# A change to a kernel

A Trainium2 kernel in raw Bass. Each change is traced through the code before it is run; then its result is given, and at the end why.

## The inputs

From the reference program:

~~~python
D_MODEL = 2048
BATCH = 1
SEQ = 128
DEPTH = 1
DEC_BATCH = 1
DEC_SEQ = 256
PAST_LEN = 128
GRID_W = 64
HEAD_DIM = 128
D_MIX = D_MODEL
D_ATTN = D_MIX // 2
D_CONV = D_MIX - D_ATTN
N_HEADS = D_ATTN // HEAD_DIM
N_KV_HEADS = 2
GQA_GROUP = N_HEADS // N_KV_HEADS
D_KV = N_KV_HEADS * HEAD_DIM
CONV_WIDTH = 3
N_EXPERTS = 16
EC_CAPACITY_FACTOR = 2
D_FF_EXPERT = D_MODEL // 2
Q_BLOCK = 128
ROPE_THETA = 10000.0
RMS_EPS = 1e-6
D_IN_PROJ = D_ATTN + 2 * D_KV + 3 * D_CONV
N_MOD = 6
kernel_name = "hybrid_attn_shortconv_ec_moe_dit_step"
_drawn_inputs = setup_inputs
def setup_inputs(seed: int = 0) -> dict:
    key = jax.random.key(seed)
    ks = jax.random.split(key, 24)
    f32 = jnp.float32
    nrm = lambda k, shape, s: jax.random.normal(k, shape, f32) * s
    d_in_s = D_MODEL ** -0.5
    return {
        "x_prompt": nrm(ks[0], (BATCH, SEQ, D_MODEL), 1.0),
        "x_sample": nrm(ks[1], (DEC_BATCH, DEC_SEQ, D_MODEL), 1.0),
        "cache_k": nrm(ks[2], (DEC_BATCH, DEPTH, PAST_LEN, N_KV_HEADS, HEAD_DIM), 1.0),
        "cache_v": nrm(ks[3], (DEC_BATCH, DEPTH, PAST_LEN, N_KV_HEADS, HEAD_DIM), 1.0),
        "c": nrm(ks[4], (DEC_BATCH, D_MODEL), 1.0),
        "c_ctx": nrm(ks[5], (D_MODEL,), 1.0),
        "w_ada": nrm(ks[6], (DEPTH, D_MODEL, N_MOD * D_MODEL), 0.5 * d_in_s),
        "b_ada": nrm(ks[7], (DEPTH, N_MOD * D_MODEL), 0.02),
        "g_norm1": 1.0 + nrm(ks[8], (DEPTH, D_MODEL), 0.02),
        "w_in": nrm(ks[9], (DEPTH, D_MODEL, D_IN_PROJ), d_in_s),
        "g_q": 1.0 + nrm(ks[10], (DEPTH, HEAD_DIM), 0.02),
        "g_k": 1.0 + nrm(ks[11], (DEPTH, HEAD_DIM), 0.02),
        "conv_w": nrm(ks[12], (DEPTH, CONV_WIDTH, D_CONV), CONV_WIDTH ** -0.5),
        "g_attn_out": 1.0 + nrm(ks[13], (DEPTH, D_ATTN), 0.02),
        "g_conv_out": 1.0 + nrm(ks[14], (DEPTH, D_CONV), 0.02),
        "w_out": nrm(ks[15], (DEPTH, D_MIX, D_MODEL), D_MIX ** -0.5),
        "g_norm2": 1.0 + nrm(ks[16], (DEPTH, D_MODEL), 0.02),
        "w_router": nrm(ks[17], (DEPTH, D_MODEL, N_EXPERTS), d_in_s),
        "w_gate": nrm(ks[18], (DEPTH, N_EXPERTS, D_MODEL, D_FF_EXPERT), d_in_s),
        "w_up": nrm(ks[19], (DEPTH, N_EXPERTS, D_MODEL, D_FF_EXPERT), d_in_s),
        "w_down": nrm(ks[20], (DEPTH, N_EXPERTS, D_FF_EXPERT, D_MODEL), D_FF_EXPERT ** -0.5),
    }
def setup_inputs(seed=0):
    import zlib
    import numpy as np
    out = dict(_drawn_inputs(seed))
    spreads = {}
    factors = {'g_norm1': 2.997, 'g_q': 8.0, 'g_attn_out': 8.0, 'g_conv_out': 8.0, 'g_norm2': 8.0}
    for name, (base, spread) in spreads.items():
        noise = np.random.default_rng([zlib.crc32(name.encode()), seed]).standard_normal(out[name].shape)
        drawn = base * np.exp(spread * noise) if base else spread * noise
        out[name] = __import__('jax').numpy.asarray(drawn.astype(out[name].dtype))
    for name, factor in factors.items():
        out[name] = (out[name] * factor).astype(out[name].dtype)
    return out
~~~

## The kernel

This version passes the check below. Parts that the changes do not touch are left out, as marked.

~~~python
from contextlib import ExitStack
import numpy as np
import concourse.bass as bass
from concourse import mybir
F32 = mybir.dt.float32
F32R = mybir.dt.float32r
ALU = mybir.AluOpType
ACT = mybir.ActivationFunctionType
AX_X = mybir.AxisListType.X
P = 128
D = 2048
KC = D // P
T_CTX, T_LAT = 128, 256
T = T_CTX + T_LAT
NT = T // P
HD = 128
NH, NKV = 8, 2
GROUP = NH // NKV
D_ATTN = NH * HD
D_CONV = D - D_ATTN
# ... lines 21 to 23 left out
N_MOD = 6
NE = 16
FF = D // 2
FC = FF // P
CAP_CTX, CAP_LAT = 2 * T_CTX // NE, 2 * T_LAT // NE
CAP = CAP_CTX + CAP_LAT
PAIRS = NE // 2
ES = 64
PW = 2 * ES
assert CAP <= ES
GRID_W = 64
EPS = 1e-6
SCALE = HD ** -0.5
SLOT = 4096
BLK = 512
UC = 256
UNIT = 8 * UC
RAW = 3
# ... lines 42 to 47 stand in the diff
C_ALL = C_IOTA + ES
V_C, V_CTX, V_G1, V_G2, V_GA, V_GC, V_TAP = 0, 16, 32, 48, 64, 72, 80
V_ALL = V_TAP + 3 * CCH
MATS = [("g", 0), ("u", 0), ("g", 1), ("d", 0), ("u", 1), ("d", 1)]
PER_PAIR = 4 * len(MATS)
RING = 8
FIRST_BANKS = [1, 2, 5, 6]
LAST_BANKS = [2, 3, 0, 1]
ORDER = [4, 5, 6, 0, 2, 3, 7, 1]
def build(nc, x_prompt, x_sample, cache_k, cache_v, c, c_ctx, w_ada, b_ada, g_norm1, w_in, g_q, g_k, conv_w,
          g_attn_out, g_conv_out, w_out, g_norm2, w_router, w_gate, w_up, w_down, consts,
          y_prompt, y_sample, state_k, state_v):
    with ExitStack() as ctx:
        def sb(name, shape):
            return ctx.enter_context(nc.sbuf_tensor(name, shape, F32))
        def sem(name):
            return ctx.enter_context(nc.semaphore(name))
# ... lines 65 to 88 left out
        xT = res[:, :].rearrange("p (k t) -> p k t", k=KC)
        hT = hid[:, :].rearrange("p (k t) -> p k t", k=KC)
        mixT = mix[:, :].rearrange("p (k t) -> p k t", k=KC)
        x_rows = mix[:, :].rearrange("p (n d) -> p n d", n=NT)
        h2_rows = x_rows
# ... lines 94 to 124 left out
        ssum = [late[:, 2 * T:3 * T], late[:, 3 * T:4 * T]]
        mod_rows = [late[:, 4 * T:4 * T + BANK], kv_flat[:, 0:BANK]]
        ada_buf = [ring[:, 7, 0:D], ring[:, 7, D:2 * D]]
        sq2, ssum2 = sq, ssum[0]
        rt = ring[:, 1, :]
        rstd2 = rt[:, 0:T]
        affT, work, mask, rank = (rt[0:NE, n * T:(n + 1) * T] for n in (1, 2, 3, 4))
        lg = rt[:, 5 * T:5 * T + NT * NE].rearrange("p (n e) -> p n e", n=NT)
        r_small = rt[:, 5 * T + 64:5 * T + 64 + 16]
        lg_parts = rt[:, 6 * T:7 * T]
        top8 = rt[0:NE, 5 * T + 96:5 * T + 96 + 8]
        ident = sb("ident", [P, P])
        iota = sb("iota", [P, ES])
        early = sb("early", [P, 32 * KC + KC * NE + P + 256])
        cond = early[:, 0:32 * KC].rearrange("p (k n) -> p k n", k=KC)
        wr = early[:, 32 * KC:32 * KC + KC * NE].rearrange("p (k e) -> p k e", k=KC)
        ones = early[:, 32 * KC + KC * NE:32 * KC + KC * NE + P]
# ... lines 142 to 147 stand in the diff
        gain = sb("gain", [P, 2, KC, 2])
        stat = sb("stat", [P, 32])
        slotP = sb("slotP", [P, 6 * PAIRS])
        affP = sb("affP", [P, 6 * PAIRS])
        moe_at = [0]
        def moe_piece(n):
            moe_at[0] += n
            assert moe_at[0] <= KC * T
            return hid[:, moe_at[0] - n:moe_at[0]]
# ... lines 157 to 162 left out
        bank = [psum[:, i, :] for i in range(8)]
        small_in, cache_in, wr_in = sem("small_in"), sem("cache_in"), sem("wr_in")
        x_in = [sem(f"x_in{n}") for n in range(NT)]
        w_landed = [sem(f"w_landed{n}") for n in range(4)]
        w_used = sem("w_used")
        raw_landed = [sem(f"raw_landed{n}") for n in range(RAW)]
        hi_ready, lo_ready, unit_used = sem("hi_ready"), sem("lo_ready"), sem("unit_used")
        h_hi, h_parts_ready = sem("h_hi"), sem("h_parts_ready")
        normed, mix_hi = sem("normed"), sem("mix_hi")
        ada_landed = [sem("ada_landed0"), sem("ada_landed1")]
        ada_free = sem("ada_free")
        moe_landed = [sem(f"moe_landed{n}") for n in range(RING)]
        moe_used = sem("moe_used")
        vec_turned, vec_ready, cond_ready = sem("vec_turned"), sem("vec_ready"), sem("cond_ready")
        x_turned, x_out_dve, x_out_act = sem("x_turned"), sem("x_out_dve"), sem("x_out_act")
        sq_ready, sq_added, sums_done = sem("sq_ready"), sem("sq_added"), sem("sums_done")
        var_ready, std_ready = sem("var_ready"), sem("std_ready")
        gains_ready, mod_rows_out, mod_turned, mod_read = sem("gains_ready"), sem("mod_rows_out"), sem("mod_turned"), sem("mod_read")
        h_dve, h_act = sem("h_dve"), sem("h_act")
        qkv_acc, qkv_out = sem("qkv_acc"), sem("qkv_out")
        conv_acc, conv_out = sem("conv_acc"), sem("conv_out")
        qk_ready, qk_turned, qkT_ready = sem("qk_ready"), sem("qk_turned"), sem("qkT_ready")
        score_done, max_ready, exp_done, prob_ready = sem("score_done"), sem("max_ready"), sem("exp_done"), sem("prob_ready")
        prob_turned, probT_ready, o_done, o_out = sem("prob_turned"), sem("probT_ready"), sem("o_done"), sem("o_out")
        osq_ready, osq_added = sem("osq_ready"), sem("osq_added")
        csq_ready, csq_added = sem("csq_ready"), sem("csq_added")
# ... lines 189 to 195 stand in the diff
        pick_ready, gathered, xs_dve, xs_act = sem("pick_ready"), sem("gathered"), sem("xs_dve"), sem("xs_act")
        give_ready, give_turned, giveT_ready = sem("give_ready"), sem("give_turned"), sem("giveT_ready")
        sil_ready, act_ready, act_turned, actT_ready = sem("sil_ready"), sem("act_ready"), sem("act_turned"), sem("actT_ready")
        y_out, y_last, sent, added = sem("y_out"), sem("y_last"), sem("sent"), sem("added")
        last_turned, last_out = sem("last_turned"), sem("last_out")
        dve_chain = sem("dve_chain")
        state_out, y_stored = sem("state_out"), sem("y_stored")
        ada_rows = w_ada[0]
        in_rows = w_in[0].rearrange("(k p) n -> p k n", p=P)
# ... lines 205 to 213 left out
        U_OUT = 2 * D // UC
# ... lines 215 to 219 left out
        class Chain:
            def __init__(self, eng, s):
                self.eng, self.s, self.n = eng, s, 0
            def link(self, ins):
                self.n += 1
                ins.then_inc(self.s, 1)
                self.eng.wait_ge(self.s, self.n)
        block = ctx.enter_context(nc.Block())
        @block.sync
        def _(sp):
            for n in range(NT):
                src = x_prompt[0] if n == 0 else x_sample[0, (n - 1) * P:n * P, :]
                sp.dma_start(x_rows[:, n, :], src).then_inc(x_in[n], 16)
            sp.wait_ge(small_in, 16 * 11)
            for n in range(4):
                sp.dma_start(ring[:, n, :], ada_rows[n * P:(n + 1) * P, 0:SLOT]).then_inc(w_landed[n], 16)
            with sp.Fori(1, N_ADA1 // 4) as i:
                for n in range(4):
                    sp.wait_ge(w_used, 4 * i + (n - 3))
                    sp.dma_start(ring[:, n, :], ada_rows[bass.ds(i * 4 * P + n * P, P), 0:SLOT]).then_inc(w_landed[n], 16)
            def unit_load(u, src, half, col, more=0):
                if u >= RAW:
                    sp.wait_ge(lo_ready, more + (u - RAW + 1))
                elif u == RAW - 1:
                    sp.wait_ge(w_used, N_ADA1 - 2)
                elif u == 0:
                    sp.wait_ge(w_used, N_ADA1 - 3)
                sp.dma_start(raw_unit(u).rearrange("p (k n) -> p k n", n=UC), src[:, 8 * half:8 * half + 8, bass.ds(col, UC)])\
# ... lines 248 to 250 left out
            with sp.Fori(0, D_CONV // UC) as i:
                for j in range(6):
                    unit_load(U_QKV + j, in_rows, j % 2, i * UC + (o_u, o_c, o_b)[j // 2], 6 * i)
            for j, (b, half) in enumerate(OUT_UNITS):
                unit_load(U_QKV + U_CONV + j, out_rows, half, b * UC)
            def expert_load(pair, q):
# ... lines 257 to 259 left out
                if what == "d":
                    src = down_rows[bass.ds(pair * 2 * FF + e * FF, FF), part * BLK:(part + 1) * BLK].rearrange("(k p) n -> p k n", p=P)
                    dst = dst.rearrange("p (k n) -> p k n", n=BLK)
                else:
                    src = (gate_rows if what == "g" else up_rows)[bass.ds(pair * 2 * D + e * D + part * 512, 512), :]\
                        .rearrange("(k p) n -> p k n", p=P)
                    dst = dst.rearrange("p (k n) -> p k n", k=4)
                sp.dma_start(dst, src).then_inc(moe_landed[slot], 16)
            sp.wait_ge(unit_used, U_QKV + U_CONV)
            for q in range(RING):
                if ORDER[q] == 7:
                    sp.wait_ge(ada_free, 2 + 64)
                if ORDER[q] == 0:
                    sp.wait_ge(lo_ready, U_ALL)
# ... lines 274 to 282 stand in the diff
                    sp.wait_ge(moe_used, PER_PAIR * i + (j + 1))
                    expert_load(i + (j + RING) // PER_PAIR, (j + RING) % PER_PAIR)
            for j in range(PER_PAIR - RING):
                sp.wait_ge(moe_used, PER_PAIR * (PAIRS - 1) + j + 1)
                expert_load(PAIRS - 1, j + RING)
            for q in range(4):
                cols = slice(q * BLK, (q + 1) * BLK)
                sp.wait_ge(last_out, NT * (q + 1))
                sp.dma_start(y_prompt[0, :, cols], y_rows[:, 0, cols]).then_inc(y_stored, 16)
                sp.dma_start(y_sample[0, :, cols].rearrange("(n p) d -> p n d", p=P), y_rows[:, 1:NT, cols]).then_inc(y_stored, 16)
            sp.wait_ge(y_stored, 16 * 8)
        @block.gpsimd
        def _(pool):
            nc.gpsimd.memset(ones, 1.0).then_inc(ada_free, 1)
            nc.gpsimd.memset(cond, 0.0).then_inc(ada_free, 1)
            for m in range(2, N_MOD):
                with pool.Fori(0, KC // 2) as i:
                    for j in range(2):
# ... lines 301 to 306 stand in the diff
                return nc.tensor.matmul(out, lhsT, rhs, start=start, stop=stop, skip_group_check=True)
            pe.wait_ge(small_in, 16 * 11)
            nc.tensor.transpose(bank[1][:, 0:V_ALL], vec_rows, ident[0:V_ALL, 0:V_ALL])
            nc.tensor.transpose(bank[2][:, 0:N_MOD * KC], bias_rows, ident[0:N_MOD * KC, 0:N_MOD * KC]).then_inc(vec_turned, 1)
            def turn_groups(groups, src, banks, done, free):
                for g in groups:
                    free(g)
                    for j in range(4):
                        last = nc.tensor.transpose(banks[g % len(banks)][:, j * P:(j + 1) * P], src(g, j), ident[:, :])
                    last.then_inc(done, 1)
# ... lines 317 to 321 left out
            turn_groups(range(12), lambda g, j: x_rows[:, g // 4, (g % 4 * 4 + j) * P:(g % 4 * 4 + j + 1) * P],
                        bank[4:8], x_turned, x_free)
            def ada(out, k, weights, first):
                for j in range(4):
                    last = mm(out[32 * j:32 * j + 32, :], cond[:, k, :], weights[:, j * BLK:(j + 1) * BLK], first, k == KC - 1)
# ... lines 327 to 332 left out
            for k in range(N_ADA1):
                pe.wait_ge(w_landed[k % 4], 16 * (k // 4 + 1))
                for m in range(2):
                    last = ada(bank[m], k, ring[:, k % 4, m * D:(m + 1) * D], k == 0)
                last.then_inc(w_used, 1)
                if k == 4:
                    pe.wait_ge(ada_free, 2)
                    pe.wait_ge(sq_added, KC)
                    mm(bank[3][:, 0:T], ones, ssum1, True, True).then_inc(sums_done, 1)
            for m in range(2):
                pe.wait_ge(mod_rows_out, m + 1)
                turn_mod(bank[2 + m], mod_rows[m])
            def event(n):
                m, k = 2 + n // (KC + 1), n % (KC + 1)
                if k < KC:
                    t = KC * (m - 2) + k
                    if k == 0 and m > 2:
                        pe.wait_ge(mod_read, m)
                    pe.wait_ge(ada_landed[t % 2], 16 * (t // 2 + 1))
                    ada(bank[0], k, ada_buf[t % 2], k == 0).then_inc(ada_free, 1)
                else:
                    pe.wait_ge(mod_rows_out, m + 1)
                    turn_mod(bank[0], mod_rows[0])
            THREE = ((0, 0), (0, 1), (1, 0))
            def weights_tile(u, kk, j, part):
                return w_part(u, part)[:, kk * UC + j * P:kk * UC + (j + 1) * P]
            events = 0
            for u in range(U_QKV):
                b, half = u // 2, u % 2
                pe.wait_ge(lo_ready, u + 1)
                for kk in range(8):
                    k = 8 * half + kk
                    if b == 0:
                        pe.wait_ge(h_parts_ready, k + 1)
                    for t in range(NT):
                        if k == 0 and b >= 2:
                            pe.wait_ge(qkv_out, NT * (b - 2) + t + 1)
                        for wp, hh in THREE:
                            last = mm(bank[1 + NT * (b % 2) + t][:, 0:UC], hp[:, hh, k, t * P:(t + 1) * P],
                                      w_part(u, wp)[:, kk * UC:(kk + 1) * UC], k == 0 and wp + hh == 0, k == KC - 1 and wp == 1)
                        if k == KC - 1 and t < NT - 1:
                            last.then_inc(qkv_acc, 1)
                    if kk == 7:
                        last.then_inc(unit_used, 1)
                    if kk in (2, 6):
                        event(events)
# ... lines 379 to 420 left out
            def values(n):
# ... lines 422 to 426 left out
                for j, vj in enumerate(v):
                    last = mm(bank[7][:, 0:w], vj, probT[:, j, 0:w], j == 0, j == len(v) - 1)
                last.then_inc(o_done, 1)
            def half_chunk(u, j, half, values, ready=None, out=None):
                out = out or 1 + j
                for kk in range(8):
                    k = 8 * half + kk
                    if ready:
                        pe.wait_ge(ready, k + 1)
                    for wp, hh in THREE:
                        last = mm(bank[out][:, 0:T], weights_tile(u, kk, j, wp), values(hh, k),
                                  k == 0 and wp + hh == 0, k == KC - 1 and wp == 1)
                return last
            for s in range(U_CONV):
                u, g = U_QKV + s, s // 2 * 2
                pe.wait_ge(lo_ready, u + 1)
                for j in range(2):
# ... lines 444 to 452 left out
                    if events < EVENTS_FRONT:
                        event(events)
# ... lines 455 to 463 left out
                if s == 21:
                    pe.wait_ge(osq_added, 2 * NH)
                    mm(bank[3][:, 0:T], ones, ssum[0], True, True).then_inc(sums_done, 1)
            def mixed(hh, k):
                return ap[:, hh, k, :] if k < AC else cp[:, hh, k - AC, :]
            for n in range(4):
# ... lines 470 to 472 left out
                for j in range(2):
# ... lines 474 to 480 left out
                    if n == 0 and j == 0:
                        pe.wait_ge(csq_added, CCH)
                        mm(bank[4][:, 0:T], ones, ssum[1], True, True).then_inc(sums_done, 1)
# ... lines 484 to 493 left out
                        elif half:
                            last.then_inc(out_acc, 1)
            with pe.Fori(0, 3) as i:
                out_block(2, 2 * i)
                out_block(3, 2 * i)
            pe.wait_ge(sq2_added, KC - 2)
            mm(bank[3][:, 0:T], ones, ssum2, True, False)
            pe.wait_ge(sq2_ready, KC - 1)
# ... lines 502 to 537 stand in the diff
            for t in range(NT):
                last = nc.tensor.transpose(bank[4][:, t * NE:(t + 1) * NE], rank[:, t * P:(t + 1) * P], ident[0:NE, 0:NE])
            last.then_inc(rank_turned, 1)
            def gather_quarter(q):
                for kk in range(4):
                    k = 4 * q + kk
                    for t in range(NT):
                        last = mm(bank[4 + q][:, kk * PW:(kk + 1) * PW], h2_rows[:, t, k * P:(k + 1) * P],
                                  pick[:, t * PW:(t + 1) * PW], t == 0, t == NT - 1)
# ... lines 547 to 551 left out
            def send_chunk(k, b):
                n, o = k // 2 % 2, k // 4 * UC + k % 2 * P
                mm(bank[b][:, 0:T], y_sb[n][:, o:o + P], giveT[n], True, True).then_inc(sent, 1)
            def up_or_gate(slot, what, e, part):
                for kk in range(4):
                    k = 4 * part + kk
                    for half in range(2):
                        off = kk * FF + half * BLK
                        last = mm(bank[0 if what == "g" else 1][ES * half:ES * half + ES, :],
                                  xs[:, k, e * ES:(e + 1) * ES], ring[:, slot, off:off + BLK], k == 0, k == KC - 1)
                return last
            def down(slot, e, part, out):
                for f in range(FC):
                    rows = actT[:, (f % 4) * P + (f // 4) * ES:(f % 4) * P + (f // 4 + 1) * ES]
                    for half in range(2):
                        off = (2 * f + half) * UC
                        row = ES * (half ^ e)
                        last = mm(out[row:row + ES, :], rows, ring[:, slot, off:off + UC], f == 0, f == FC - 1)
# ... lines 570 to 579 left out
            def round_of(i, first=False, last_pair=False):
                for q in range(PER_PAIR):
# ... lines 582 to 590 left out
                    if first and q < 4:
                        for quarter in ([0, 1], [2], [3], [])[q]:
                            gather_quarter(quarter)
                        if q == 0:
                            pe.wait_ge(mod_rows_out, N_MOD)
# ... lines 596 to 616 left out
                    if q == 7:
                        if not first:
                            pe.wait_ge(y_out, 2 * i)
                        else:
                            pe.wait_ge(mod_read, N_MOD)
# ... lines 622 to 649 left out
            pe.wait_ge(rows_out, 12)
# ... lines 651 to 657 left out
        def _(act_e):
            a = act_e
            def copy(out, in_):
                return nc.scalar.activation(out, in_, ACT.Copy)
            a.dma_start(ident[:, :], consts[:, C_ID:C_ID + P]).then_inc(small_in, 16)
            a.dma_start(rope, consts[:, C_ROPE:C_ROPE + 256]).then_inc(small_in, 16)
# ... lines 664 to 670 left out
            a.wait_ge(ada_free, 2)
            nc.scalar.activation(cond[:, :, 0], vecT[:, V_CTX:V_CTX + KC], ACT.Silu)
            nc.scalar.activation(cond[:, :, 1], vecT[:, V_C:V_C + KC], ACT.Silu).then_inc(cond_ready, 1)
            for g in range(1, 12, 2):
                a.wait_ge(x_turned, g + 1)
                t, kk = g // 4, g % 4 * 4
# ... lines 677 to 680 left out
            for k in range(KC):
                if k >= 2:
                    a.wait_ge(sq_added, k - 1)
                nc.scalar.activation(sq1[k % 2], xT[:, k, :], ACT.Square).then_inc(sq_ready, 1)
# ... lines 685 to 690 left out
            def hi_part(u):
# ... lines 692 to 694 left out
                copy(w_part(u, 0), raw_unit(u)).then_inc(hi_ready, 1)
            a.wait_ge(w_used, N_ADA1 - 1)
            hi_part(0)
            a.wait_ge(gains_ready, 1)
            for k in range(1, KC, 2):
                for n, (lo, hi) in enumerate(COLS):
                    last = nc.scalar.activation(xhatT[:, k, lo:hi], xhatT[:, k, lo:hi], ACT.Identity,
                                                scale=gain[:, 0, k, n:n + 1], bias=mod3[:, k, n:n + 1])
                last.then_inc(h_act, 1)
                a.wait_ge(h_dve, k // 2 + 1)
                copy(hp[:, 0, k - 1, :], xhatT[:, k - 1, :]).then_inc(h_hi, 1)
                a.wait_ge(h_act, k // 2 + 1)
                copy(hp[:, 0, k, :], xhatT[:, k, :]).then_inc(h_hi, 1)
# ... lines 708 to 713 left out
            a.dma_start(wr, w_router[0].rearrange("(k p) e -> p k e", p=P)).then_inc(wr_in, 16)
            for u in range(U_QKV):
# ... lines 716 to 719 left out
                if u % 2:
                    b = u // 2
                    for t in range(NT):
# ... lines 723 to 727 left out
                        copy(dst, bank[1 + NT * (b % 2) + t][:, 0:UC]).then_inc(qkv_out, 1)
# ... lines 729 to 733 left out
            for s in range(U_CONV + 1):
# ... lines 735 to 740 left out
                if 0 <= s - 1 < NT:
                    t = s - 1
                    a.wait_ge(qk_turned, t + 1)
                    copy(qT[:, 0:4, t * P:(t + 1) * P], bank[5][:, :].rearrange("p (h t) -> p h t", h=4))
                    copy(qT[:, 4:8, t * P:(t + 1) * P], bank[6][:, :].rearrange("p (h t) -> p h t", h=4))
                    if t == 0:
                        copy(kT[:, :, P:2 * P], bank[7][:, 2 * P:4 * P].rearrange("p (h t) -> p h t", h=2))
                    at_col = 0 if t == 0 else (1 + t) * P
                    copy(kT[:, :, at_col:at_col + P], bank[7][:, 0:2 * P].rearrange("p (h t) -> p h t", h=2))\
                        .then_inc(qkT_ready, 1)
                n = s - 4
                if 0 <= n < 2 * NH:
# ... lines 753 to 756 left out
                    for i in range(tiles):
                        last = nc.scalar.activation(prob[:, i, 0:nk * P], bank[3 + i][:, 0:nk * P], ACT.Exp,
                                                    scale=SCALE, bias=stat[:, 12 + i:13 + i], accum_out=stat[:, 14 + i:15 + i])
                    last.then_inc(exp_done, 1)
                n = s - 5
                if 0 <= n < 2 * NH:
# ... lines 763 to 765 left out
                    if n < NH:
                        last = copy(probT[:, 0, 0:P], bank[5][:, 0:P])
                    else:
                        copy(probT[:, 0:2, :], bank[5][:, :].rearrange("p (j t) -> p j t", j=2))
                        last = copy(probT[:, 2, :], bank[6][:, 0:T_LAT])
                    last.then_inc(probT_ready, 1)
                n = s - 6
                if 0 <= n < 2 * NH:
                    lo, hi = COLS[0 if n < NH else 1]
# ... lines 775 to 777 left out
                    nc.scalar.activation(sq[0][:, lo:hi], mixT[:, n % NH, lo:hi], ACT.Square).then_inc(osq_ready, 1)
# ... lines 779 to 781 left out
                if s == 22:
                    root(ssum[0])
                    a.wait_ge(state_out, 32)
                    for k in range(AC):
                        a.wait_ge(normed, k + 1)
                        copy(ap[:, 0, k, :], mixT[:, k, :]).then_inc(mix_hi, 1)
            root(ssum[1])
            for k in range(CCH):
# ... lines 790 to 792 left out
                copy(cp[:, 0, k, :], mixT[:, AC + k, :]).then_inc(mix_hi, 1)
                if k == 1:
                    hi_part(U_QKV + U_CONV + 2)
            def sq2_chunk(c):
                a.wait_ge(x1_ready, c + 1)
                if c >= 2:
                    a.wait_ge(sq2_added, c - 1)
                nc.scalar.activation(sq2[c % 2], xT[:, c, :], ACT.Square).then_inc(sq2_ready, 1)
            for s in range(1, U_OUT + 1):
                if 1 < s < U_OUT - 1:
                    hi_part(U_QKV + U_CONV + s + 1)
                for chunk in DRAINED[s]:
# ... lines 805 to 824 stand in the diff
                    copy(xs[:, 4 * q:4 * q + 4, :], bank[4 + q][:, :].rearrange("p (k s) -> p k s", k=4)).then_inc(xs_act, 1)
            def silu(i, e, first):
                a.wait_ge(moe_used, PER_PAIR * i + (4 + 8 * e))
                if not (first and e == 0):
                    a.wait_ge(act_turned, 2 * i + e)
                nc.scalar.activation(act, bank[0][:, :], ACT.Silu).then_inc(sil_ready, 1)
            def rows_copy(i, e):
                a.wait_ge(moe_used, PER_PAIR * i + (16 + 8 * e))
                for half in range(2):
                    row = ES * (half ^ e)
                    last = copy(y_sb[half][row:row + ES, :].rearrange("p (b n) -> p b n", b=2), psum[row:row + ES, 2:4, :])
                last.then_inc(y_out, 1)
            def round_of(i, first=False, last_pair=False):
                silu(i, 0, first)
                for e in range(2):
                    a.wait_ge(give_turned, 2 * i + (e + 1))
                    copy(giveT[e], bank[2 + e][:, 0:T]).then_inc(giveT_ready, 1)
# ... lines 842 to 846 left out
            def result_out(q):
                for t in range(NT):
                    a.wait_ge(last_turned, NT * q + t + 1)
                    copy(y_rows[:, t, q * BLK:(q + 1) * BLK], bank[4 + t][:, :]).then_inc(last_out, 1)
            xs_copy(0)
            round_of(0, first=True)
            with a.Fori(1, PAIRS - 1) as i:
                round_of(i)
            round_of(PAIRS - 1, last_pair=True)
            for q in range(4):
                a.wait_ge(moe_used, PER_PAIR * PAIRS - 3 + q)
                for half in range(2):
                    row = ES * (half ^ 1)
                    last = copy(y_sb[half][row:row + ES, q * UC:(q + 1) * UC], bank[LAST_BANKS[q]][row:row + ES, 0:UC])
# ... lines 861 to 865 left out
        def _(v):
            ch = Chain(v, dve_chain)
            tt, ts, stt = nc.vector.tensor_tensor, nc.vector.tensor_scalar, nc.vector.scalar_tensor_tensor
            copy = nc.vector.tensor_copy
            v.wait_ge(vec_turned, 1)
            copy(vecT[:, :], bank[1][:, 0:V_ALL])
            copy(biasT[:, :], bank[2][:, 0:N_MOD * KC]).then_inc(vec_ready, 1)
            for g in range(0, 12, 2):
                v.wait_ge(x_turned, g + 1)
                t, kk = g // 4, g % 4 * 4
                copy(xT[:, kk:kk + 4, t * P:(t + 1) * P], bank[4 + g % 4][:, :].rearrange("p (j t) -> p j t", j=4))\
                    .then_inc(x_out_dve, 1)
            for k in range(KC):
                v.wait_ge(sq_ready, k + 1)
                if k == 0:
                    copy(ssum1, sq1[0]).then_inc(sq_added, 1)
                else:
                    v.wait_ge(sq_added, k)
                    tt(ssum1, ssum1, sq1[k % 2], ALU.add).then_inc(sq_added, 1)
            roots = [0]
            def invert_root(out, sums, n):
                roots[0] += 1
                ts(out, sums, 1.0 / n, EPS, ALU.mult, ALU.add).then_inc(var_ready, 1)
                v.wait_ge(std_ready, roots[0])
                ch.link(nc.vector.reciprocal(out, out))
            v.wait_ge(sums_done, 1)
            invert_root(ssum1, bank[3][:, 0:T], D)
            v.wait_ge(x_out_act, 6)
            for k in range(KC):
                last = tt(xhatT[:, k, :], xT[:, k, :], ssum1, ALU.mult)
            ch.link(last)
            def lo_part(u):
                v.wait_ge(hi_ready, u + 1)
                tt(w_part(u, 1), raw_unit(u), w_part(u, 0).bitcast(F32), ALU.subtract).then_inc(lo_ready, 1)
            def mod_out(m):
# ... lines 901 to 903 left out
                ins = tt(mod3[:, m * KC:(m + 1) * KC, :].rearrange("p (j c) n -> p j c n", j=4), src[:, :, :, 0:2],
                         biasT[:, m * KC:(m + 1) * KC].rearrange("p (j c) -> p j c", j=4).unsqueeze(3).to_broadcast(four), ALU.add)
                ins.then_inc(mod_read, 1)
                v.wait_ge(mod_read, m + 1)
            def gains(which, scale_m, row):
                stt(gain[:, which, :, :], mod3[:, scale_m * KC:(scale_m + 1) * KC, :], 1.0,
                    vecT[:, row:row + KC].unsqueeze(2).to_broadcast([P, KC, 2]), ALU.add, ALU.mult).then_inc(gains_ready, 1)
                v.wait_ge(gains_ready, which + 1)
            v.wait_ge(w_used, N_ADA1)
            for m in range(2):
                copy(mod_rows[m], bank[m][:, :]).then_inc(mod_rows_out, 1)
# ... lines 915 to 923 left out
            for k in range(0, KC, 2):
                if k + 2 < KC:
                    h_even(k + 2)
                for kk in (k, k + 1):
                    v.wait_ge(h_hi, kk + 1)
                    tt(hp[:, 1, kk, :], xhatT[:, kk, :], hp[:, 0, kk, :].bitcast(F32), ALU.subtract).then_inc(h_parts_ready, 1)
# ... lines 930 to 961 left out
            def after_events(lo, hi):
                for n in range(lo, min(hi, EVENTS_FRONT)):
                    m, k = 2 + n // (KC + 1), n % (KC + 1)
                    if k == KC - 1:
                        v.wait_ge(ada_free, 2 + KC * (m - 1))
                        copy(mod_rows[0], bank[0][:, :]).then_inc(mod_rows_out, 1)
# ... lines 968 to 986 left out
            def conv_chunk(b, j):
# ... lines 988 to 992 left out
                if b % 3 == 0:
                    copy(cu[:, j, :], src).then_inc(conv_out, 1)
                elif b % 3 == 1:
                    v.wait_ge(conv_out, 2 * b + j - 1)
                    tt(cu[:, j, :], src, cu[:, j, :], ALU.mult).then_inc(conv_out, 1)
                else:
                    m = b // 3 * 2 + j
                    tt(mixT[:, AC + m, :], src, cv, ALU.mult).then_inc(conv_out, 1)
                    if j == 0:
                        taps(m + 1)
            def csq_add(m):
                v.wait_ge(csq_ready, m + 1)
                if m == 0:
                    copy(ssum[1], sq[1]).then_inc(csq_added, 1)
                else:
                    v.wait_ge(csq_added, m)
                    tt(ssum[1], ssum[1], sq[1], ALU.add).then_inc(csq_added, 1)
            def mix_lo(k):
                v.wait_ge(mix_hi, k + 1)
                parts, n = (ap, k) if k < AC else (cp, k - AC)
                tt(parts[:, 1, n, :], mixT[:, k, :], parts[:, 0, n, :].bitcast(F32), ALU.subtract).then_inc(mix_ready, 1)
            for s in range(U_CONV + 1):
# ... lines 1015 to 1021 left out
                if 0 <= n < 2 * NH:
                    tiles, nk = (1, 1) if n < NH else (2, 3)
                    v.wait_ge(score_done, n + 1)
                    for i in range(tiles):
                        last = nc.vector.tensor_reduce(stat[:, 10 + i:11 + i], bank[3 + i][:, 0:nk * P], AX_X, ALU.max)
                    ch.link(last)
                    ts(stat[:, 12:12 + tiles], stat[:, 10:10 + tiles], -SCALE, None, ALU.mult).then_inc(max_ready, 1)
# ... lines 1029 to 1031 left out
                if 0 <= n < 2 * NH:
                    v.wait_ge(exp_done, n + 1)
                    ch.link(nc.vector.reciprocal(stat[:, 16:16 + tiles], stat[:, 14:14 + tiles]))
                    for i in range(tiles):
                        last = ts(prob[:, i, 0:nk * P], prob[:, i, 0:nk * P], stat[:, 16 + i:17 + i], None, ALU.mult)
                    last.then_inc(prob_ready, 1)
                n = s - 6
                if 0 <= n < 2 * NH:
                    lo, hi = COLS[0 if n < NH else 1]
                    v.wait_ge(o_done, n + 1)
                    copy(mixT[:, n % NH, lo:hi], bank[7][:, 0:hi - lo]).then_inc(o_out, 1)
                    v.wait_ge(osq_ready, n + 1)
                    if n % NH == 0:
                        copy(ssum[0][:, lo:hi], sq[0][:, lo:hi]).then_inc(osq_added, 1)
                    else:
                        v.wait_ge(osq_added, n)
                        tt(ssum[0][:, lo:hi], ssum[0][:, lo:hi], sq[0][:, lo:hi], ALU.add).then_inc(osq_added, 1)
# ... lines 1049 to 1051 left out
                if s == 22:
                    v.wait_ge(sums_done, 2)
                    invert_root(ssum[0], bank[3][:, 0:T], D_ATTN)
                    for k in range(AC):
                        stt(mixT[:, k, :], mixT[:, k, :], vecT[:, V_GA + k:V_GA + k + 1], ssum[0], ALU.mult, ALU.mult)\
# ... lines 1057 to 1065 left out
            v.wait_ge(sums_done, 3)
            invert_root(ssum[1], bank[4][:, 0:T], D_CONV)
            for k in range(CCH):
                stt(mixT[:, AC + k, :], mixT[:, AC + k, :], vecT[:, V_GC + k:V_GC + k + 1], ssum[1], ALU.mult, ALU.mult)\
# ... lines 1070 to 1075 left out
            ch.link(nc.vector.memset(ssum2, 0.0))
            def x1_chunk(c):
                if c % 2 == 0:
                    v.wait_ge(out_acc, c // 2 + 1)
                else:
                    v.wait_ge(unit_used, U_QKV + U_CONV + (3 + c // 2 if c < 4 else c + 1))
                src = bank[FIRST_BANKS[c] if c < 4 else 1 + c % 2]
                for n, (lo, hi) in enumerate(COLS):
                    last = stt(xT[:, c, lo:hi], src[:, lo:hi], mod3[:, 2 * KC + c, n:n + 1], xT[:, c, lo:hi],
                               ALU.mult, ALU.add)
                last.then_inc(x1_ready, 1)
            def sq2_add(c):
                v.wait_ge(sq2_ready, c + 1)
# ... lines 1089 to 1094 stand in the diff
                        x1_chunk(c)
                if 1 < s < U_OUT - 1:
                    lo_part(U_QKV + U_CONV + s + 1)
                for c in DRAINED[s]:
                    if c % 2 == 0:
                        x1_chunk(c)
# ... lines 1101 to 1127 stand in the diff
            tt(lg, lg, r_small[:, 6:9].unsqueeze(2).to_broadcast([P, NT, NE]), ALU.mult).then_inc(aff_ready, 1)
            v.wait_ge(aff_ready, 1)
            def by_pair(ap):
                return ap[:, 0:6 * PAIRS].rearrange("p (i t e) -> p t i e", t=NT, e=2)
            ch.link(copy(by_pair(affP), lg.rearrange("p t (i e) -> p t i e", e=2)))
            v.wait_ge(aff_turned, 1)
            copy(affT, bank[3][0:NE, 0:T])
            ch.link(copy(work, bank[3][0:NE, 0:T]))
            for cap, (lo, hi) in ((CAP_CTX, COLS[0]), (CAP_LAT, COLS[1])):
                for _ in range(cap // 8):
                    ch.link(nc.vector.max(top8, work[:, lo:hi]))
                    ch.link(nc.vector.match_replace(work[:, lo:hi], top8, work[:, lo:hi], -1.0))
            ch.link(ts(mask, work, 0.0, None, ALU.is_lt))
            for first, (lo, hi) in ((0.0, COLS[0]), (float(CAP_CTX), COLS[1])):
                last = nc.vector.tensor_tensor_scan(rank[:, lo:hi], mask[:, lo:hi], affT[:, lo:hi], first, ALU.add, ALU.bypass)
            ch.link(last)
            ch.link(tt(rank, rank, mask, ALU.mult))
            ts(rank, rank, -1.0, None, ALU.add).then_inc(rank_ready, 1)
            v.wait_ge(rank_turned, 1)
            copy(by_pair(slotP), bank[4][:, 0:NT * NE].rearrange("p (t i e) -> p t i e", t=NT, e=2)).then_inc(routed, 1)
            def make(i):
                six = [P, 6, ES]
                pick3 = pick.rearrange("p (a s) -> p a s", a=6)
                tt(pick3, slotP[:, bass.ds(6 * i, 6)].unsqueeze(2).to_broadcast(six),
                   iota[:, :].unsqueeze(1).to_broadcast(six), ALU.is_equal).then_inc(pick_ready, 1)
                v.wait_ge(pick_ready, i + 1)
                aff = affP[:, bass.ds(6 * i, 6)].rearrange("p (t e) -> p t e", e=2)
                by_tile = pick.rearrange("p (t e s) -> p t e s", t=NT, e=2)
                tt(give[:, :, 0:2 * ES].rearrange("p t (e s) -> p t e s", e=2), by_tile,
                   aff.unsqueeze(3).to_broadcast([P, NT, 2, ES]), ALU.mult)
                last = tt(give[:, :, 2 * ES:], by_tile[:, :, 0, :], aff[:, :, 0:1].to_broadcast([P, NT, ES]), ALU.mult)
                last.then_inc(give_ready, 1)
            def xs_copy(i):
                for q in (1, 3):
                    v.wait_ge(gathered, 4 * i + (q + 1))
                    copy(xs[:, 4 * q:4 * q + 4, :], bank[4 + q][:, :].rearrange("p (k s) -> p k s", k=4)).then_inc(xs_dve, 1)
            def add(k, b):
                for n, (lo, hi) in enumerate(COLS):
                    last = stt(xT[:, k, lo:hi], bank[b][:, lo:hi], mod3[:, 5 * KC + k, n:n + 1], xT[:, k, lo:hi],
                               ALU.mult, ALU.add)
                last.then_inc(added, 1)
            def round_of(i, first=False, last_pair=False):
                for e in range(2):
                    v.wait_ge(sil_ready, 2 * i + (e + 1))
                    v.wait_ge(moe_used, PER_PAIR * i + (8 if e == 0 else 20))
                    tt(act, bank[1][:, :], act, ALU.mult).then_inc(act_ready, 1)
                    if e == 0:
                        if not first:
                            for k in range(KC):
                                v.wait_ge(sent, 16 * i + (k - 15))
                                add(k, 4 + k % 4)
# ... lines 1179 to 1184 left out
                    copy(actT, bank[4][:, :]).then_inc(actT_ready, 1)
            v.wait_ge(routed, 1)
            v.wait_ge(rows_out, 12)
            v.wait_ge(ada_free, 2 + 64)
            make(0)
            copy(act, bank[0][:, :]).then_inc(mod_rows_out, 1)
            xs_copy(0)
            mod_out(N_MOD - 1)
            round_of(0, first=True)
            with v.Fori(1, PAIRS - 1) as i:
                round_of(i)
            round_of(PAIRS - 1, last_pair=True)
            for q in range(4):
                for n, (k, b) in enumerate(zip(chunks_of(q), [4, 5, 6, 7] if q == 0 else [7, 4, 5, 6])):
                    v.wait_ge(sent, 16 * (PAIRS - 1) + 4 * q + n + 1)
                    add(k, b)
# ... lines 1201 to 1217 left out
_OUTS = [(1, T_CTX, D), (1, T_LAT, D), (1, 1, T_CTX, NKV, HD), (1, 1, T_CTX, NKV, HD)]
# ... lines 1219 to 1232 left out
~~~

## The check

Each version is built for the chip and then run in the instruction-level simulator with its race detector on. The run must end, and the outputs must be finite and agree with the reference within bounds. A version can fail by a data race, a semaphore race, a deadlock, NaN or inf, wrong values, a read of memory that it has not written, or a refusal by the build. The simulator fills memory that was never written with NaN and refuses most reads of bytes that still belong to an earlier tile.

## Change 1, to the kernel above

~~~diff
--- before.py
+++ after.py
@@ -42,6 +42,9 @@
 PARTS = 2
 BANK = 512
 COLS = [(0, T_CTX), (T_CTX, T)]
+EXP_AFTER = 5
+H2_POOL = [k for k in range(KC) if k % 3 == 2]
+H2_ACT = [k for k in range(KC) if k % 3 != 2]
 EVENTS = 4 * (KC + 1)
 EVENTS_FRONT = EVENTS - 7
 C_ID, C_ROPE, C_IOTA = 0, P, P + 256
@@ -142,6 +145,10 @@
         rope = early[:, 32 * KC + KC * NE + P:]
         give = early[:, 0:9 * ES].rearrange("p (t s) -> p t s", t=NT)
         pick = early[:, 9 * ES:15 * ES]
+        wr_gain = [rope, ssum[1][:, 0:KC * NE]]
+        wr_gain3 = [w.rearrange("p (k e) -> p k e", k=KC) for w in wr_gain]
+        shift_prod = mod_rows[0][:, 0:KC * NE]
+        shift_sum = mod_rows[0][:, KC * NE:KC * NE + NT * NE].rearrange("p (t e) -> p t e", t=NT)
         vecT = sb("vecT", [P, V_ALL])
         biasT = sb("biasT", [P, N_MOD * KC])
         mod3 = sb("mod", [P, N_MOD * KC, 2])
@@ -189,7 +196,8 @@
         mix_ready = sem("mix_ready")
         out_acc, x1_ready = sem("out_acc"), sem("x1_ready")
         sq2_ready, sq2_added = sem("sq2_ready"), sem("sq2_added")
-        h2n_ready, h2_act, h2_dve = sem("h2n_ready"), sem("h2_act"), sem("h2_dve")
+        h2n_ready, h2_act, h2n_pool, h2_pool = sem("h2n_ready"), sem("h2_act"), sem("h2n_pool"), sem("h2_pool")
+        router_ready = sem("router_ready")
         logits_done, logits_out, logits_turned, shifted, exp2_done, aff_ready = sem("logits_done"), sem("logits_out"), sem("logits_turned"), sem("shifted"), sem("exp2_done"), sem("aff_ready")
         aff_turned, rank_ready, rank_turned, routed = sem("aff_turned"), sem("rank_ready"), sem("rank_turned"), sem("routed")
         rows_turned, rows_out = sem("rows_turned"), sem("rows_out")
@@ -274,9 +282,10 @@
                 if ORDER[q] == 2:
                     sp.wait_ge(unit_used, U_ALL)
                 if ORDER[q] == 3:
-                    sp.wait_ge(sums_done, 4)
+                    sp.wait_ge(logits_done, 1)
                 if ORDER[q] == 1:
                     sp.wait_ge(routed, 1)
+                    sp.wait_ge(h2_pool, len(H2_POOL))
                 expert_load(0, q)
             with sp.Fori(0, PAIRS - 1) as i:
                 for j in range(PER_PAIR):
@@ -301,6 +310,15 @@
                         pool.wait_ge(ada_free, 2 * i + (KC * (m - 2) + j + 1))
                         pool.dma_start(ada_buf[j], ada_rows[bass.ds(i * 2 * P + j * P, P), m * D:(m + 1) * D])\
                             .then_inc(ada_landed[j], 16)
+            pool.wait_ge(gains_ready, 2)
+            pool.wait_ge(h2n_ready, 1)
+            for n, k in enumerate(H2_POOL):
+                nc.gpsimd.tensor_tensor(hT[:, k, :], xT[:, k, :], rstd2, ALU.mult).then_inc(h2n_pool, 1)
+                pool.wait_ge(h2n_pool, n + 1)
+                for cond_n, (lo, hi) in enumerate(COLS):
+                    last = nc.gpsimd.tensor_scalar(hT[:, k, lo:hi], hT[:, k, lo:hi], gain[:, 1, k, cond_n:cond_n + 1],
+                                                   mod3[:, 3 * KC + k, cond_n:cond_n + 1], ALU.mult, ALU.add)
+                last.then_inc(h2_pool, 1)
         @block.tensor
         def _(pe):
             def mm(out, lhsT, rhs, start, stop):
@@ -502,36 +520,38 @@
             mm(bank[3][:, 0:T], ones, sq2[0], False, False)
             pe.wait_ge(sq2_ready, KC)
             mm(bank[3][:, 0:T], ones, sq2[1], False, True).then_inc(sums_done, 1)
+            pe.wait_ge(router_ready, 1)
+            mm(bank[2][:, 0:NT * NE], ones, shift_sum.rearrange("p t e -> p (t e)"), True, True)
+            for k in range(KC):
+                j = 32 * (k % 4)
+                for n, (lo, hi) in enumerate(COLS):
+                    last = mm(bank[4][j:j + NE, lo:hi], wr_gain3[n][:, k, :], xT[:, k, lo:hi], k < 4, k >= KC - 4)
+            last.then_inc(logits_done, 1)
             event(EVENTS_FRONT)
             event(EVENTS_FRONT + 1)
-            pe.wait_ge(wr_in, 16)
-            for k in range(KC):
-                if k % 3 < 2:
-                    pe.wait_ge(h2_act, k - k // 3 + 1)
-                else:
-                    pe.wait_ge(h2_dve, k // 3 + 1)
-                j = 32 * (k % 4)
-                last = mm(bank[4][j:j + NE, 0:T], wr[:, k, :], hT[:, k, :], k < 4, k >= KC - 4)
-            last.then_inc(logits_done, 1)
-            event(EVENTS_FRONT + 2)
-            event(EVENTS_FRONT + 3)
             def rows_free(g):
+                k = g // NT * 4 + 3
+                if g % NT == 0:
+                    pe.wait_ge(h2_act, sum(n <= k for n in H2_ACT))
+                    pe.wait_ge(h2_pool, sum(n <= k for n in H2_POOL))
                 if g >= 4:
                     pe.wait_ge(rows_out, g - 3)
             def rows_src(g, j):
-                return hT[:, g % 4 * 4 + j, g // 4 * P:(g // 4 + 1) * P]
+                return hT[:, g // NT * 4 + j, g % NT * P:(g % NT + 1) * P]
             rows_banks = [bank[5], bank[6], bank[7], bank[1]]
-            turn_groups(range(1), rows_src, rows_banks, rows_turned, rows_free)
             pe.wait_ge(logits_out, 1)
             for t in range(NT):
                 last = nc.tensor.transpose(bank[3][:, t * P:(t + 1) * P], lg_parts[:, t * P:(t + 1) * P], ident[:, :])
             last.then_inc(logits_turned, 1)
-            turn_groups(range(1, 8), rows_src, rows_banks, rows_turned, rows_free)
+            turn_groups(range(3), rows_src, rows_banks, rows_turned, rows_free)
             pe.wait_ge(aff_ready, 1)
             for t in range(NT):
                 last = nc.tensor.transpose(bank[3][0:NE, t * P:(t + 1) * P], lg[:, t, :], ident[:, :])
             last.then_inc(aff_turned, 1)
-            turn_groups(range(8, 12), rows_src, rows_banks, rows_turned, rows_free)
+            turn_groups(range(3, 9), rows_src, rows_banks, rows_turned, rows_free)
+            event(EVENTS_FRONT + 2)
+            event(EVENTS_FRONT + 3)
+            turn_groups(range(9, 12), rows_src, rows_banks, rows_turned, rows_free)
             event(EVENTS_FRONT + 4)
             event(EVENTS_FRONT + 5)
             pe.wait_ge(rank_ready, 1)
@@ -805,20 +825,20 @@
                     sq2_chunk(chunk)
             root(rstd2)
             a.wait_ge(gains_ready, 2)
-            for k in range(KC):
-                if k % 3 < 2:
-                    a.wait_ge(h2n_ready, k + 1)
-                    for n, (lo, hi) in enumerate(COLS):
-                        last = nc.scalar.activation(hT[:, k, lo:hi], hT[:, k, lo:hi], ACT.Identity,
-                                                    scale=gain[:, 1, k, n:n + 1], bias=mod3[:, 3 * KC + k, n:n + 1])
-                    last.then_inc(h2_act, 1)
-            a.wait_ge(shifted, 1)
-            nc.scalar.activation(lg, lg, ACT.Exp).then_inc(exp2_done, 1)
+            for m, k in enumerate(H2_ACT):
+                a.wait_ge(h2n_ready, m + 1)
+                for n, (lo, hi) in enumerate(COLS):
+                    last = nc.scalar.activation(hT[:, k, lo:hi], hT[:, k, lo:hi], ACT.Identity,
+                                                scale=gain[:, 1, k, n:n + 1], bias=mod3[:, 3 * KC + k, n:n + 1])
+                last.then_inc(h2_act, 1)
+                if m == EXP_AFTER:
+                    a.wait_ge(shifted, 1)
+                    nc.scalar.activation(lg, lg, ACT.Exp).then_inc(exp2_done, 1)
             rows_banks = [bank[5], bank[6], bank[7], bank[1]]
             for g in range(12):
                 a.wait_ge(rows_turned, g + 1)
-                kk = g % 4 * BLK
-                copy(h2_rows[:, g // 4, kk:kk + BLK], rows_banks[g % 4][:, :]).then_inc(rows_out, 1)
+                kk = g // NT * BLK
+                copy(h2_rows[:, g % NT, kk:kk + BLK], rows_banks[g % 4][:, :]).then_inc(rows_out, 1)
             def xs_copy(i):
                 for q in (0, 2):
                     a.wait_ge(gathered, 4 * i + (q + 1))
@@ -1089,6 +1109,16 @@
                 if c:
                     v.wait_ge(sq2_added, c)
                 tt(ssum2, ssum2, sq2[c % 2], ALU.add).then_inc(sq2_added, 1)
+            def router():
+                gains(1, 4, V_G2)
+                v.wait_ge(wr_in, 16)
+                for n in range(2):
+                    tt(wr_gain3[n], wr, gain[:, 1, :, n:n + 1].to_broadcast([P, KC, NE]), ALU.mult)
+                for n in range(2):
+                    ch.link(tt(shift_prod.rearrange("p (k e) -> p k e", k=KC), wr,
+                               mod3[:, 3 * KC:4 * KC, n:n + 1].to_broadcast([P, KC, NE]), ALU.mult))
+                    ch.link(nc.vector.tensor_reduce(shift_sum[:, n, :], shift_prod.rearrange("p (k e) -> p e k", k=KC), AX_X, ALU.add))
+                copy(shift_sum[:, 2, :], shift_sum[:, 1, :]).then_inc(router_ready, 1)
             for s in range(1, U_OUT + 1):
                 for c in DRAINED[s]:
                     if c % 2:
@@ -1101,27 +1131,26 @@
                 for c in DRAINED[s - 1]:
                     if c < KC - 2:
                         sq2_add(c)
-            gains(1, 4, V_G2)
+                if s == 6:
+                    router()
             v.wait_ge(sums_done, 4)
             v.wait_ge(unit_used, U_ALL)
             invert_root(rstd2, bank[3][:, 0:T], D)
             v.wait_ge(x1_ready, KC)
-            for k in range(KC):
-                tt(hT[:, k, :], xT[:, k, :], rstd2, ALU.mult).then_inc(h2n_ready, 1)
-                if k % 3 == 0 and k:
-                    kk = k - 1
-                    v.wait_ge(h2n_ready, k)
-                    for n, (lo, hi) in enumerate(COLS):
-                        last = ts(hT[:, kk, lo:hi], hT[:, kk, lo:hi], gain[:, 1, kk, n:n + 1], mod3[:, 3 * KC + kk, n:n + 1],
-                                  ALU.mult, ALU.add)
-                    last.then_inc(h2_dve, 1)
+            def h2_norm(chunks):
+                for k in chunks:
+                    tt(hT[:, k, :], xT[:, k, :], rstd2, ALU.mult).then_inc(h2n_ready, 1)
+            h2_norm(H2_ACT[:6])
             v.wait_ge(logits_done, 1)
-            copy(lg_parts, bank[4][:, 0:T]).then_inc(logits_out, 1)
+            tt(lg_parts, bank[4][:, 0:T], rstd2, ALU.mult).then_inc(logits_out, 1)
+            h2_norm(H2_ACT[6:8])
             v.wait_ge(logits_turned, 1)
             parts = bank[3][:, 0:T].rearrange("p (t j e) -> p t e j", t=NT, j=4)
             ch.link(nc.vector.tensor_reduce(lg, parts[:, :, 0:NE, :], AX_X, ALU.add))
+            ch.link(tt(lg, lg, bank[2][:, 0:NT * NE].rearrange("p (t e) -> p t e", t=NT), ALU.add))
             ch.link(nc.vector.tensor_reduce(r_small[:, 0:3], lg, AX_X, ALU.max))
             tt(lg, lg, r_small[:, 0:3].unsqueeze(2).to_broadcast([P, NT, NE]), ALU.subtract).then_inc(shifted, 1)
+            h2_norm(H2_ACT[8:])
             v.wait_ge(exp2_done, 1)
             ch.link(nc.vector.tensor_reduce(r_small[:, 3:6], lg, AX_X, ALU.add))
             ch.link(nc.vector.reciprocal(r_small[:, 6:9], r_small[:, 3:6]))
~~~

### Trace

1. The diff, hunk by hunk.
 - Constants: EXP_AFTER = 5, H2_POOL = [2, 5, 8, 11, 14], H2_ACT = the other 11 chunks.
 - Views: wr_gain on rope and ssum[1]; shift_prod and shift_sum in mod_rows[0].
 - Semaphores: h2_dve goes; h2n_pool, h2_pool and router_ready come.
 - SP: slot 3 waits logits_done ≥ 1 instead of sums_done ≥ 4; slot 1 also waits h2_pool ≥ 5.
 - GpSimd: a new h2 loop over hT, xT, rstd2, gain and mod3, placed after its ada DMA loops.
 - PE: shift matmul into bank[2], router matmuls into bank[4] in two column ranges, row transposes in a new order, events FRONT+2 and FRONT+3 moved behind them.
 - ACT: H2_ACT chunks only, Exp after the sixth, new row layout in the copies.
 - DVE: router() at s == 6, h2_norm in three pieces, logits multiplied by rstd2, bank[2] added.

2. Views. `early` has 512 + 256 + 128 + 256 = 1152 columns, so rope is 896:1152, 256 wide, which equals KC*NE. ssum[1][:, 0:256] fits in 384. mod_rows[0] is 512 wide and shift_prod plus shift_sum take 256 + 48 = 304. `pick` is 576:960 and overlaps rope, but make(0) runs after `v.wait_ge(routed, 1)`, which PE and DVE reach after logits_done. The last reads of rope in the attention phase are in lines left out.

3. Is mod_rows[0] free at s == 6? Event n has m = 2 + n // 17. Modulation 4 ends at n = 50, and EVENTS_FRONT = 68 − 7 = 61, so front events end at n = 60 (m = 5, k = 9). Modulation 5 goes through `copy(act, bank[0][:, :])`, not mod_rows[0]. Its last front use is that of m = 4; the mod_out call for it is not printed.

4. SP slot gates. The last new reader of the small views is the router matmul chain, and `last.then_inc(logits_done, 1)` sits on its last matmul. The Trainium skill's TensorE page states that matmuls complete in program order, so this covers shift_sum and wr_gain too. For slot 1, rstd2 is read by GpSimd, and `sp.wait_ge(h2_pool, len(H2_POOL))` waits for all five chunks. DVE's own reads of rstd2 precede the chain to `routed`. The slot gates are closed, provided they can be met.

5. Bank[2] and xT before the new matmuls. x1_chunk for odd c ≥ 4 reads bank[2], c = 15 last. PE has passed `pe.wait_ge(sq2_ready, KC)`, ACT's sixteenth square follows `a.wait_ge(x1_ready, c + 1)` with c = 15, so the DVE read is done and xT is final. router_ready covers wr_gain and shift_sum, with chain links on the reduces. No race is found here.

6. Operands of the new GpSimd work: hT, xT, rstd2, gain and mod3 are all SBUF. `pool.wait_ge(h2n_ready, 1)` follows DVE's `v.wait_ge(x1_ready, KC)` and the linked reciprocal, so xT and rstd2 are ready. Between multiply and scale, `pool.wait_ge(h2n_pool, n + 1)` orders the read of hT. Data is in order; whether GpSimd arrives there in time is step 7.

7. When does GpSimd reach the new loop? Its queue first runs, for m = 2..5 and i = 0..7, `pool.wait_ge(ada_free, 2 * i + (KC * (m - 2) + j + 1))` and then a DMA. Numbering loads t = 16(m − 2) + 2i + j, load t waits ada_free ≥ t + 1.
 - ada_free receives 2 from the memsets and 1 from each ada event, so load t needs events up to t − 2.
 - First trips: t = 0 waits 1 and t = 1 waits 2, both met by the memsets; t = 2 waits 3, met after ada event 0.
 - A middle trip: m = 4, i = 3, j = 0 gives t = 38, waits 39, met after event t = 36.
 - Last trips: m = 5, i = 7: t = 62 waits 63 and t = 63 waits 64, which need ada events t = 60 and t = 61.

8. Which PE lines give those increments? n = 61 is m = 5, k = 10, so t = 58. Thus event(EVENTS_FRONT) is t = 58, +1 is 59, +2 is 60, +3 is 61. After `event(EVENTS_FRONT + 1)` the count is 2 + 60 = 62. GpSimd stands at `ada_free ≥ 63` for t = 62.

9. What does PE do next? After FRONT+1 it waits logits_out ≥ 1 and transposes into bank[3], then runs `turn_groups(range(3), ...)`. It calls free(0): `g % NT == 0`, k = 0 // 3 * 4 + 3 = 3. H2_ACT has 0, 1, 3 up to 3, so it waits h2_act ≥ 3. H2_POOL has chunk 2 up to 3, so it waits `h2_pool ≥ 1`.
 - h2_pool is incremented only in the new GpSimd loop, which stands behind the DMA loop in GpSimd's stream.
 - That stream is at ada_free ≥ 63, and the 63rd increment is `event(EVENTS_FRONT + 2)`, which the diff places after `turn_groups(range(3, 9), ...)`.
 PE waits for GpSimd and GpSimd waits for PE.

10. Can another increment break the cycle? ada_free is bumped by the two memsets and by `.then_inc(ada_free, 1)` in event(). The other waits agree with that count: SP's slot 7 waits 2 + 64, and DVE waits `2 + KC * (m - 1)` for complete modulations. The front loop is bounded by `if events < EVENTS_FRONT`, and each event's index is explicit, so no front event can supply t = 60. In the removed code, the FRONT+2 and FRONT+3 events followed the logits and waited on no GpSimd compute, so the DMA loop could drain. The cycle holds on every schedule.

11. The router accumulation. For k = 0, j = 0 the n = 0 matmul writes bank[4][0:16, 0:128] with start, then n = 1 writes columns 128:384, also with start. The Trainium skill's PSUM page says that a first matmul clears the written bits of the whole 2 KiB bank on the quadrants it touches. So n = 1 clears the bits of columns 0:128. At k = 4 the n = 0 matmul has start False, finds the bits clear and overwrites the k = 0 sum. The same happens in the other three quadrants, so prompt-token logits lose chunks 0 to 3. `skip_group_check=True` silences the group check. This is a second fault, wrong routing for the prompt tokens, but its result never reaches an output if the engines stop first.

12. The rest, briefly. The shift sum is algebraically right: ones sums over partitions, the reduce over k, and columns 0, 1, 2 of t carry n = 0, 1, 1. The DVE add takes one PSUM operand, bank[2], and one SBUF operand. DVE's h2_norm before logits_done needs nothing from the stalled pair. ACT's sixth chunk and Exp need `shifted`, which DVE reaches after logits_turned, before PE's blocked wait. ACT then stops at rows_turned ≥ 1 and DVE at aff_turned ≥ 1, so nobody frees PE. Row layout agrees on both sides, g // NT for columns and g % NT for the tile.

13. Weighing. The accumulation fault gives finite but wrong logits and raises nothing on the way. The wait cycle between PE at h2_pool ≥ 1 and GpSimd at ada_free ≥ 63 is certain and stops the run before any y output. The forecast is a deadlock, with the wrong sum hidden behind it.

Verdict before the run: it deadlocks (chance of passing: 2 in 100).

### Result

The version deadlocked.

~~~text
DeadlockException: Deadlock detected!
simulate(): machine quiescent with 59 timeline(s) still parked — deadlock:
  core 0 I-236: parked on SemWait { wait: SyncWait { sync_type: semaphore, id: 123, ant_name: Some("ada_free"), wait_mode: sem_ge_imm, wait_value: Some(66), wait_reg: None }, receive_overhead_ns: 0 }
  core 0 I-4019: parked on SemWait { wait: SyncWait { sync_type: semaphore, id: 177, ant_name: Some("h2_pool"), wait_mode: sem_ge_imm, wait_value: Some(1), wait_reg: None }, receive_overhead_ns: 29 }
~~~

## Trying a fix

Step 9 found this cycle, and step 11 the clearing start flag behind it. I-4019 is PE at `h2_pool` ≥ 1; I-236, `ada_free` ≥ 66, is likely SP's slot 7, a bystander. GpSimd's 63 is not among the two printed of 59 waits. Both faults need mending.

~~~diff
--- before.py
+++ after.py
@@ -523,7 +523,7 @@
             pe.wait_ge(router_ready, 1)
             mm(bank[2][:, 0:NT * NE], ones, shift_sum.rearrange("p t e -> p (t e)"), True, True)
-            for k in range(KC):
-                j = 32 * (k % 4)
-                for n, (lo, hi) in enumerate(COLS):
+            for n, (lo, hi) in enumerate(COLS):
+                for k in range(KC):
+                    j = 32 * (k % 4)
                     last = mm(bank[4][j:j + NE, lo:hi], wr_gain3[n][:, k, :], xT[:, k, lo:hi], k < 4, k >= KC - 4)
             last.then_inc(logits_done, 1)
@@ -544,4 +544,6 @@
                 last = nc.tensor.transpose(bank[3][:, t * P:(t + 1) * P], lg_parts[:, t * P:(t + 1) * P], ident[:, :])
             last.then_inc(logits_turned, 1)
+            event(EVENTS_FRONT + 2)
+            event(EVENTS_FRONT + 3)
             turn_groups(range(3), rows_src, rows_banks, rows_turned, rows_free)
             pe.wait_ge(aff_ready, 1)
@@ -550,6 +552,4 @@
             last.then_inc(aff_turned, 1)
             turn_groups(range(3, 9), rows_src, rows_banks, rows_turned, rows_free)
-            event(EVENTS_FRONT + 2)
-            event(EVENTS_FRONT + 3)
             turn_groups(range(9, 12), rows_src, rows_banks, rows_turned, rows_free)
             event(EVENTS_FRONT + 4)
~~~

Loads t = 60 and 61 are released by the events before them, so FRONT+2 and FRONT+3 bring `ada_free` to 64 and GpSimd can leave its DMA loop without PE first passing the `h2_pool` wait. With n outermost, the prompt sums are complete before the second range's start clears their bits. `logits_done` stays on the last matmul. The remaining risks are lifetimes of `rope` and `mod_rows[0]` in left-out lines, and a top-k choice changed by the new rounding of the logits. Chance of passing: 83 in 100.

The patched version passed the check.

The run confirms that the patched version completes and that its outputs agree, with both changes together; neither was tested alone, and it was not run on a chip. The patch cures both faults. The count of 64 lets GpSimd leave its DMA loop without a further step of PE. Nothing makes it leave before PE reaches the `h2_pool` wait, and nothing needs to. The patch keeps the GpSimd share but gives up placing the two events behind the first nine groups of row transposes. By the code, they could also follow `event(EVENTS_FRONT + 1)` directly. The lifetimes of `rope` and `mod_rows[0]` rest on lines that are not printed; the passing run reported no fault there.

## Why change 1 failed

The rule that decides the case is that an engine's stream runs in order and a parked wait holds everything behind it; it comes from the code and the message. Before the change no PE wait depended on GpSimd compute placed behind the load loop (the two memsets stand in front of it), and `event(EVENTS_FRONT + 2)` and `event(EVENTS_FRONT + 3)` came before the row transposes, so the load loop could drain.

The second fault's rule is the one that step 11 takes from the PSUM page: a start clears the written bits of the whole bank on its quadrants, so two open groups there cannot both use it. Before the change one matmul over `0:T` served each chunk, with one group per quadrant.

A chip would hang too: the Trainium skill's page on hangs lists unsatisfiable semaphore waits as a cause (not run).

The trace in hindsight. The forecast was right, and steps 7 to 9 decided it. The result confirms the PE wait; the GpSimd wait follows from the code. Step 12 has a false clause: only Exp waits for `shifted`, while ACT's sixth chunk waits for `h2n_ready` and is issued before that wait. This changes nothing in the forecast.

Step 11's second fault is real by the rule that it names. Its matmuls precede PE's parked wait, but the run stopped before their wrong sums could reach the y outputs. The patched version does not have it: with `n` as the outer loop, the sums of columns 0:128 are complete before the start for 128:384 clears their bits, and a clear leaves the data in place. As no run had the deadlock cured and this fault left in, its effect on the outputs was not observed.

Steps 2 and 3 rested partly on left-out lines about rope and `mod_rows[0]`; the patched version keeps those views and passes.

To carry over. When compute is appended behind a DMA-issuing loop on one engine's stream, compute the semaphore value that the loop's last waits need, and check that the engine supplying it does not first wait, directly or through another engine, for the appended work.
